# SSD mixer: the block-to-block half of the token mixing moved from per-head matrices to one factored matmul per group

A Trainium2 kernel in raw Bass, reviewed for correctness before it was run.

## The reference

~~~python
import math
import jax
import jax.numpy as jnp
from jax import lax
import numpy as np
D_MODEL = 1024
BATCH = 1
SEQ = 256
DEPTH = 1
N_ATTN_HEADS = 8
HEAD_DIM = 64
D_ATTN = N_ATTN_HEADS * HEAD_DIM
ROT_DIM = HEAD_DIM // 4
ROPE_THETA = 500000.0
MOBA_BLOCK = 256
MOBA_TOPK = 3
MOBA_Q_CHUNK = 32
N_SSM_HEADS = 16
SSM_HEAD_DIM = 64
D_SSM = N_SSM_HEADS * SSM_HEAD_DIM
SSM_GROUPS = 2
SSM_HEADS_PER_GROUP = N_SSM_HEADS // SSM_GROUPS
D_STATE = 128
CONV_K = 4
SSD_CHUNK = 256
D_CONV = D_SSM + 2 * SSM_GROUPS * D_STATE
DT_MIN = 0.001
DT_MAX = 0.1
D_MIX = D_ATTN + D_SSM
D_IN_PROJ = 3 * D_ATTN + D_SSM + D_CONV + N_SSM_HEADS
SPLIT_POINTS = (D_ATTN, 2 * D_ATTN, 3 * D_ATTN, 3 * D_ATTN + D_SSM, 3 * D_ATTN + D_SSM + D_CONV)
D_FF = 2816
FFN_RESIDUAL_WEIGHT = 0.5
EPS = 1e-6
kernel_name = "hymba_moba_ssd_macaron_layer"
def rms_norm(x, w):
    xf = x.astype(jnp.float32)
    y = xf * lax.rsqrt(jnp.mean(xf * xf, axis=-1, keepdims=True) + EPS)
    return (y * w.astype(jnp.float32)).astype(x.dtype)
def swiglu(h, w1, w3, w2):
    return (jax.nn.silu(h @ w1) * (h @ w3)) @ w2
def pad_seq(t, axis, multiple):
    pad = (-t.shape[axis]) % multiple
    widths = [(0, 0)] * t.ndim
    widths[axis] = (0, pad)
    return jnp.pad(t, widths)
def rotary_tables(seq_len):
    inv_freq = ROPE_THETA ** (-jnp.arange(0, ROT_DIM, 2, dtype=jnp.float32) / ROT_DIM)
    ang = jnp.arange(seq_len, dtype=jnp.float32)[:, None] * inv_freq[None, :]
    return jnp.cos(ang), jnp.sin(ang)
def partial_rotary(t, cos, sin):
    half = ROT_DIM // 2
    tf = t[..., :ROT_DIM].astype(jnp.float32)
    r1, r2 = tf[..., :half], tf[..., half:]
    rot = jnp.concatenate([r1 * cos - r2 * sin, r2 * cos + r1 * sin], axis=-1)
    return jnp.concatenate([rot.astype(t.dtype), t[..., ROT_DIM:]], axis=-1)
def moba_attention(q, k, v):
    Bn, Hn, S, Dh = q.shape
    q, k, v = (pad_seq(t, 2, MOBA_BLOCK) for t in (q, k, v))
    S_pad = q.shape[2]
    nb = S_pad // MOBA_BLOCK
    topk = min(MOBA_TOPK, nb)
    kb = k.reshape(Bn, Hn, nb, MOBA_BLOCK, Dh)
    vb = v.reshape(Bn, Hn, nb, MOBA_BLOCK, Dh)
    k_mean = jnp.mean(kb.astype(jnp.float32), axis=3)
    n_chunks = S_pad // MOBA_Q_CHUNK
    q_chunks = jnp.moveaxis(q.reshape(Bn, Hn, n_chunks, MOBA_Q_CHUNK, Dh), 2, 0)
    b_idx = jnp.arange(Bn)[:, None, None, None]
    h_idx = jnp.arange(Hn)[None, :, None, None]
    scale = Dh ** -0.5
    L = MOBA_BLOCK
    def one_chunk(args):
        q_c, c = args
        q_pos = c * MOBA_Q_CHUNK + jnp.arange(MOBA_Q_CHUNK)
        own = (c * MOBA_Q_CHUNK) // MOBA_BLOCK
        gate = jnp.einsum('bhqd,bhnd->bhqn', q_c.astype(jnp.float32), k_mean)
        fully_past = jnp.arange(nb) < own
        gate = jnp.where(fully_past, gate, -jnp.inf)
        top_val, top_idx = lax.top_k(gate, topk)
        valid = jnp.isfinite(top_val)
        k_sel = kb[b_idx, h_idx, top_idx]
        v_sel = vb[b_idx, h_idx, top_idx]
        s_sel = jnp.einsum('bhqd,bhqjld->bhqjl', q_c, k_sel).astype(jnp.float32) * scale
        s_sel = jnp.where(valid[..., None], s_sel, -jnp.inf).reshape(Bn, Hn, MOBA_Q_CHUNK, topk * L)
        k_own = lax.dynamic_index_in_dim(kb, own, axis=2, keepdims=False)
        v_own = lax.dynamic_index_in_dim(vb, own, axis=2, keepdims=False)
        s_own = jnp.einsum('bhqd,bhld->bhql', q_c, k_own).astype(jnp.float32) * scale
        k_pos = own * MOBA_BLOCK + jnp.arange(MOBA_BLOCK)
        s_own = jnp.where(k_pos[None, :] <= q_pos[:, None], s_own, -jnp.inf)
        p = jax.nn.softmax(jnp.concatenate([s_sel, s_own], axis=-1), axis=-1).astype(v.dtype)
        p_sel = p[..., :topk * L].reshape(Bn, Hn, MOBA_Q_CHUNK, topk, L)
        p_own = p[..., topk * L:]
        return (jnp.einsum('bhqjl,bhqjld->bhqd', p_sel, v_sel)
                + jnp.einsum('bhql,bhld->bhqd', p_own, v_own))
    out = lax.map(one_chunk, (q_chunks, jnp.arange(n_chunks)))
    out = jnp.moveaxis(out, 0, 2).reshape(Bn, Hn, S_pad, Dh)
    return out[:, :, :S]
def causal_depthwise_conv(u, w, b):
    C = u.shape[-1]
    y = lax.conv_general_dilated(u, w[:, None, :].astype(u.dtype), window_strides=(1,),
                                 padding=[(CONV_K - 1, 0)],
                                 dimension_numbers=('NWC', 'WIO', 'NWC'),
                                 feature_group_count=C)
    return y + b
def segsum(a):
    T = a.shape[-1]
    cs = jnp.cumsum(a, axis=-1)
    diff = cs[..., :, None] - cs[..., None, :]
    mask = jnp.tril(jnp.ones((T, T), dtype=bool))
    return jnp.where(mask, diff, -jnp.inf)
def ssd_mixer(z, xBC, dt_raw, conv_w, conv_b, dt_bias, A_log, D_skip, norm_w):
    Bn, S, _ = xBC.shape
    G, R, P, N, Lc = SSM_GROUPS, SSM_HEADS_PER_GROUP, SSM_HEAD_DIM, D_STATE, SSD_CHUNK
    xBC = jax.nn.silu(causal_depthwise_conv(xBC, conv_w, conv_b))
    xs, Bm, Cm = jnp.split(xBC, (D_SSM, D_SSM + G * N), axis=-1)
    dt = jax.nn.softplus(dt_raw.astype(jnp.float32) + dt_bias.astype(jnp.float32))
    A = -jnp.exp(A_log.astype(jnp.float32)).reshape(G, R)
    xs, Bm, Cm, dt = (pad_seq(t, 1, Lc) for t in (xs, Bm, Cm, dt))
    S_pad = xs.shape[1]
    nc = S_pad // Lc
    X = xs.reshape(Bn, nc, Lc, G, R, P)
    Bc = Bm.reshape(Bn, nc, Lc, G, N)
    Cc = Cm.reshape(Bn, nc, Lc, G, N)
    dtc = dt.reshape(Bn, nc, Lc, G, R)
    a = jnp.transpose(dtc * A, (0, 3, 4, 1, 2))
    a_cs = jnp.cumsum(a, axis=-1)
    Xdt = X * dtc[..., None]
    decay_in = jnp.exp(segsum(a))
    CB = jnp.einsum('bclgn,bcsgn->bgcls', Cc, Bc)
    y_diag = jnp.einsum('bgrcls,bcsgrp->bclgrp', CB[:, :, None] * decay_in, Xdt)
    decay_states = jnp.exp(a_cs[..., -1:] - a_cs)
    states = jnp.einsum('bclgn,bgrcl,bclgrp->bcgrpn', Bc, decay_states, Xdt)
    states = jnp.concatenate([jnp.zeros_like(states[:, :1]), states], axis=1)
    a_last = jnp.pad(a_cs[..., -1], ((0, 0), (0, 0), (0, 0), (1, 0)))
    decay_chunk = jnp.exp(segsum(a_last))
    states = jnp.einsum('bgrzc,bcgrpn->bzgrpn', decay_chunk, states)[:, :-1]
    y_off = jnp.einsum('bclgn,bcgrpn,bgrcl->bclgrp', Cc, states, jnp.exp(a_cs))
    y = y_diag + y_off + X * D_skip.astype(jnp.float32).reshape(G, R)[:, :, None]
    y = y.reshape(Bn, S_pad, D_SSM)[:, :S]
    y = y * jax.nn.silu(z.astype(jnp.float32))
    y = rms_norm(y.reshape(Bn, S, G, D_SSM // G), norm_w.reshape(G, D_SSM // G))
    return y.reshape(Bn, S, D_SSM).astype(z.dtype)
def setup_inputs(seed: int = 0) -> dict:
    key = jax.random.key(seed)
    ks = jax.random.split(key, 20)
    f32 = jnp.float32
    def normal(k, shape, scale):
        return jax.random.normal(k, shape, f32) * scale
    def gain(k, shape):
        return 1.0 + 0.02 * jax.random.normal(k, shape, f32)
    dt_init = jnp.exp(jax.random.uniform(ks[9], (DEPTH, N_SSM_HEADS), f32,
                                         math.log(DT_MIN), math.log(DT_MAX)))
    return {
        "x": normal(ks[0], (BATCH, SEQ, D_MODEL), 1.0),
        "ffn1_norm": gain(ks[1], (DEPTH, D_MODEL)),
        "ffn1_w1": normal(ks[2], (DEPTH, D_MODEL, D_FF), D_MODEL ** -0.5),
        "ffn1_w3": normal(ks[3], (DEPTH, D_MODEL, D_FF), D_MODEL ** -0.5),
        "ffn1_w2": normal(ks[4], (DEPTH, D_FF, D_MODEL), D_FF ** -0.5),
        "mix_norm": gain(ks[5], (DEPTH, D_MODEL)),
        "w_in": normal(ks[6], (DEPTH, D_MODEL, D_IN_PROJ), D_MODEL ** -0.5),
        "conv_w": normal(ks[7], (DEPTH, CONV_K, D_CONV), CONV_K ** -0.5),
        "conv_b": normal(ks[8], (DEPTH, D_CONV), 0.01),
        "dt_bias": dt_init + jnp.log(-jnp.expm1(-dt_init)),
        "A_log": jnp.log(jax.random.uniform(ks[10], (DEPTH, N_SSM_HEADS), f32, 1.0, 16.0)),
        "D_skip": 1.0 + 0.1 * jax.random.normal(ks[11], (DEPTH, N_SSM_HEADS), f32),
        "attn_out_norm": gain(ks[12], (DEPTH, D_ATTN)),
        "ssd_out_norm": gain(ks[13], (DEPTH, D_SSM)),
        "w_out": normal(ks[14], (DEPTH, D_MIX, D_MODEL), D_MIX ** -0.5),
        "ffn2_norm": gain(ks[15], (DEPTH, D_MODEL)),
        "ffn2_w1": normal(ks[16], (DEPTH, D_MODEL, D_FF), D_MODEL ** -0.5),
        "ffn2_w3": normal(ks[17], (DEPTH, D_MODEL, D_FF), D_MODEL ** -0.5),
        "ffn2_w2": normal(ks[18], (DEPTH, D_FF, D_MODEL), D_FF ** -0.5),
        "final_norm": gain(ks[19], (D_MODEL,)),
    }
def reference(x, ffn1_norm, ffn1_w1, ffn1_w3, ffn1_w2, mix_norm, w_in, conv_w, conv_b,
              dt_bias, A_log, D_skip, attn_out_norm, ssd_out_norm, w_out,
              ffn2_norm, ffn2_w1, ffn2_w3, ffn2_w2, final_norm):
    Bn, S, _ = x.shape
    cos, sin = rotary_tables(S)
    def heads(t):
        return t.reshape(Bn, S, N_ATTN_HEADS, HEAD_DIM).transpose(0, 2, 1, 3)
    for l in range(DEPTH):
        h = rms_norm(x, ffn1_norm[l])
        x = x + FFN_RESIDUAL_WEIGHT * swiglu(h, ffn1_w1[l], ffn1_w3[l], ffn1_w2[l])
        h = rms_norm(x, mix_norm[l])
        proj = h @ w_in[l]
        q, k, v, z, xBC, dt_raw = jnp.split(proj, SPLIT_POINTS, axis=-1)
        attn = moba_attention(partial_rotary(heads(q), cos, sin),
                              partial_rotary(heads(k), cos, sin), heads(v))
        attn = rms_norm(attn.transpose(0, 2, 1, 3).reshape(Bn, S, D_ATTN), attn_out_norm[l])
        ssd = ssd_mixer(z, xBC, dt_raw, conv_w[l], conv_b[l], dt_bias[l], A_log[l],
                        D_skip[l], ssd_out_norm[l])
        x = x + jnp.concatenate([attn, ssd], axis=-1) @ w_out[l]
        h = rms_norm(x, ffn2_norm[l])
        x = x + FFN_RESIDUAL_WEIGHT * swiglu(h, ffn2_w1[l], ffn2_w3[l], ffn2_w2[l])
    return rms_norm(x, final_norm)
_drawn_inputs = setup_inputs
def setup_inputs(seed=0):
    import zlib
    import numpy as np
    out = dict(_drawn_inputs(seed))
    spreads = {}
    factors = {'ffn1_norm': 4.797,
     'conv_b': 7.336,
     'attn_out_norm': 6.924,
     'ssd_out_norm': 4.88,
     'ffn2_norm': 8.0,
     'final_norm': 2.846}
    for name, (base, spread) in spreads.items():
        noise = np.random.default_rng([zlib.crc32(name.encode()), seed]).standard_normal(out[name].shape)
        drawn = base * np.exp(spread * noise) if base else spread * noise
        out[name] = jnp.asarray(drawn.astype(out[name].dtype))
    for name, factor in factors.items():
        out[name] = (out[name] * factor).astype(out[name].dtype)
    return out
~~~

## The kernel before

This version passed the check below.

Parts that the change does not touch are left out, as marked.

~~~python
from contextlib import ExitStack
import numpy as np
import concourse.bass as bass
from concourse import mybir
P = 128
SEQ, D, F = 256, 1024, 2816
TT = SEQ // P
KD = D // P
HEADS, HD, ROT = 8, 64, 16
D_ATTN = HEADS * HD
SH, SP_, GROUPS = 16, 64, 2
D_SSM = SH * SP_
N_STATE, TAPS = 128, 4
D_CONV = D_SSM + 2 * GROUPS * N_STATE
D_IN = 3 * D_ATTN + D_SSM + D_CONV + SH
D_MIX = D_ATTN + D_SSM
CT = D_CONV // P
EPS = 1e-6
THETA = 500000.0
MASKED = -(2.0 ** 99)
RAW_SLOTS, HALF_SLOTS = 3, 6
HALF = 1024
FT = F // P
FI = FT // 2
WIDE_FROM = 2
DOWN_ORDER = (1, 2, 4, 6, 5, 7, 3)
DOWN_PARTS = (4, 5, 5, 7)
PAIRS = FI - 1
LAST_PAIR = FI - 1
MIX_UNIT0 = 3 * FI
CONV_ORDER = (8, 9, 10, 11, 0, 1, 2, 3, 4, 5, 6, 7)
CHUNKS = ("z0", "q", "k", "z1", "v")
M_CHUNK = {"z0": 0, "q": 16, "k": 20, "z1": 24, "v": 28}
M_CONV, M_OUT = 4, 32
CHUNK_COL = {"q": 0, "k": D_ATTN, "v": 2 * D_ATTN, "z0": 3 * D_ATTN, "z1": 3 * D_ATTN + 512}
OUT_ROWS = (4, 5, 6, 7, 8, 9, 10, 11, 0, 1, 2, 3)
MIX_HALVES = 12 + 4 * len(CHUNKS) + 12
MIX_UNITS = MIX_HALVES // 2
MIX_HALF0 = 4 * FI
MIX_SLOT = (4, 3, 2, 5, 0, 1)
FFN_SLOT = ((0, 1, 3, 5), (0, 1, 2, 5))
SPLIT_LEFT, SPLIT_REST = 4, (2, 3)
# ... lines 43 to 46 left out
P_BANK = {1: 4, 2: 0, 3: 1, 4: 2, 5: 5, 6: 6, 7: 7}
GU_BANK = 3
C_ID, C_TRI, C_COS, C_SIN, C_SEL, C_AHEAD, C_END = 0, 128, 384, 416, 448, 464, 720
LEAST = -3.0e38
DT_ROWS = 3 * SH
# ... lines 52 to 67 left out
def build(nc, x_in, w1s, w3s, w2s, norms, w_in, conv_w, conv_b, dt_bias, A_log, D_skip,
          attn_norm, ssd_norm, w_out, consts, out):
    f32, f32r = mybir.dt.float32, mybir.dt.float32r
    ALU, ACT, AX = mybir.AluOpType, mybir.ActivationFunctionType, mybir.AxisListType
    with ExitStack() as ctx:
        def sb(name, shape, dtype=f32):
            return ctx.enter_context(nc.sbuf_tensor(name, shape, dtype))
        def sem(name):
            return ctx.enter_context(nc.semaphore(name))
# ... lines 77 to 86 left out
        ROW = 96
# ... lines 88 to 98 left out
        cs_heads = nc.dram_tensor("cs_heads", (SH, SEQ), f32, kind="Internal").ap()
# ... lines 100 to 104 left out
        with ExitStack() as ahead_of_kv:
            odd_hi = ahead_of_kv.enter_context(nc.sbuf_tensor("odd_hi", [P, 2, HALF], f32r))
# ... lines 107 to 110 left out
        with ExitStack() as mixer:
            xbc, qT, kT = (mixer.enter_context(nc.sbuf_tensor(name, shape, f32)) for name, shape in (
# ... lines 113 to 115 left out
        with ExitStack() as ahead_of_sums:
            odd_lo = ahead_of_sums.enter_context(nc.sbuf_tensor("odd_lo", [P, 2, HALF], f32r))
# ... lines 118 to 145 left out
        bank = ctx.enter_context(nc.psum_tensor("bank", [P, 8, 512], f32))
        G_BANK, U_BANK = 4, 5
        PAIR_T_BANK = 6
        T_BANKS = (6, 7)
# ... lines 150 to 241 left out
        cs_tok_ready = sem("cs_tok_ready")
        csT_done = sem("csT_done")
        csT_ready = sem("csT_ready")
        cs_stored = sem("cs_stored")
        cs_loaded = [sem(f"cs_loaded{j}") for j in range(4)]
        tap_ready = sem("tap_ready")
        taps_done = sem("taps_done")
        xbc_ready = sem("xbc_ready")
        cb_done = sem("cb_done")
        cb_ready = sem("cb_ready")
        cb_masked = sem("cb_masked")
        xT_done = sem("xT_done")
        x_tok_ready = sem("x_tok_ready")
        skip_ready = sem("skip_ready")
        proj_out = sem("proj_out")
        decay_arg = sem("decay_arg")
        decay_ready = sem("decay_ready")
        m_ready = sem("m_ready")
        y_done = sem("y_done")
        y_added = sem("y_added")
        gated = sem("gated")
        rotated = sem("rotated")
        qkT_done = sem("qkT_done")
        qkT_ready = sem("qkT_ready")
        scores_done = sem("scores_done")
        max_ready = sem("max_ready")
        probs_ready = sem("probs_ready")
        probsT_done = sem("probsT_done")
        probsT_ready = sem("probsT_ready")
        pv_done = sem("pv_done")
        out_stored = sem("out_stored")
        block = ctx.enter_context(nc.Block())
        def cs_row(h):
            if h < 8:
                return norm_w[:, h // 4, (h % 4) * SEQ:(h % 4 + 1) * SEQ]
            t, c = h % 4 // 2, h % 2 * SEQ
            return normed[:, t, c:c + SEQ] if h < 12 else z_silu[:, t, 512 + c:512 + c + SEQ]
        def cols_half(t, half):
            return t.rearrange("p (k f) -> p k f", k=KD)[:, :, half * P:(half + 1) * P]
        def by_tile(t):
            return t.rearrange("p (k f) -> p k f", k=KD)
        def ffn_half(n, i, odd, kind):
            r = raw[:, (FFN_UNIT0[n] + kind) % RAW_SLOTS, :]
            return 4 * i + (FFN_HALF0[n] + 2 * odd + kind), FFN_SLOT[n][first_even(n, i, odd) + kind], cols_half(r, odd)
        def first_even(n, i, odd):
            return 2 if (n, odd) == (1, 0) and isinstance(i, int) and i == 0 else 2 * odd
        def odd_src(kind):
            return ffn_half(1, 0, 1, kind)[2]
        def w2_raw(n, odd):
            return raw_odd if odd else raw[:, (FFN_UNIT0[n] + 2) % RAW_SLOTS, :]
        def w2_blocks(n, odd):
            return w2_raw(n, odd).rearrange("p (b c) -> p b c", b=4)
        def w2_wait(eng, n, i, odd):
            if odd:
                eng.wait_ge(raw_odd_loaded, i * 8 + (8 + 8 * PAIRS * n))
            else:
# ... lines 298 to 309 left out
        def ffn_load(eng, n, i, kind):
            s = (FFN_UNIT0[n] + kind) % RAW_SLOTS
            dst = raw[:, s, :]
            src = (w1s, w3s)[kind][n].rearrange("(k p) f -> p k f", p=P)[:, :, bass.ts(i, 2 * P)]
            eng.dma_start(dst.rearrange("p (k f) -> p k f", k=KD), src).then_inc(raw_loaded[s], 16)
        def mix_load(eng, u):
            s = (MIX_UNIT0 + u) % RAW_SLOTS
# ... lines 317 to 325 left out
            else:
                r = OUT_ROWS[2 * (u - M_OUT // 2)]
                src = w_out.rearrange("(t p) d -> p t d", p=P)[:, r:r + 2, :]
                dst = dst.rearrange("p (t d) -> p t d", t=2)
            eng.dma_start(dst, src).then_inc(raw_loaded[s], 16)
        @block.sync
        def _(sp):
# ... lines 333 to 350 left out
            def gate_up_loads(n, i):
                for kind in range(2):
                    if n or not isinstance(i, int) or i > 1:
                        sp.wait_ge(half_ready, 4 * i + (FFN_HALF0[n] - 4 + 2 + kind + 1))
                    ffn_load(sp, n, i, kind)
            def w2_load(n, i, odd, wait=True):
                if wait:
                    sp.wait_ge(corner_ready, i + (PAIRS * n - 1))
# ... lines 359 to 397 left out
            for t, c in ((0, 1), (0, 0), (1, 0)):
# ... lines 399 to 402 left out
                cols = slice(c * 512, (c + 1) * 512)
                sp.dma_start(out[t * P:(t + 1) * P, cols], normed[:, t, cols]).then_inc(out_stored, 16)
            sp.wait_ge(out_stored, 16 * 2 * TT)
        @block.gpsimd
        def _(pool):
            steps = [0]
            def step(ins):
                steps[0] += 1
                ins.then_inc(pool_step, 1)
                pool.wait_ge(pool_step, steps[0])
            pool.memset(cs_rows[:, :, :], 0.0).then_inc(zeros_ready, 1)
# ... lines 414 to 545 left out
        def _(act):
# ... lines 547 to 676 left out
            def copy_halves(n, i, odd, kind):
# ... lines 678 to 683 left out
                act.activation(halves[:, kind, :, :].rearrange("p j l -> p (j l)"), bank[:, GU_BANK, :],
                               ACT.Copy).then_inc(halves_copied, 1)
            def silu_sum(n, i, odd):
                act.wait_ge(halves_added, wide_tile(n, i, odd) + 1)
                act.activation(silu_g, silu_g, ACT.Silu).then_inc(silu_ready, 1)
            def product_hi(n, i, odd, cols=SEQ):
                if odd == 0:
                    act.wait_ge(first_products, PAIRS * n + i)
                act.wait_ge(gu_ready, looped(n, i, odd) + 1)
                act.activation(gu_hi[:, odd, 0:cols], gu[:, odd, 0:cols], ACT.Copy).then_inc(gu_hi_ready, 1)
            def ffn_step(n, i, parity):
                copy_halves(n, i, 0, 0)
# ... lines 696 to 722 left out
            def pair_silu(n, t):
                act.wait_ge(pair_done, 2 * n + t + 1)
                g = bank[:, t, :].rearrange("p (j c) -> p j c", j=2)[:, :, 0:P]
                dst = z_silu[:, t, 0:2 * P].rearrange("p (j c) -> p j c", j=2)
                act.activation(dst, g, ACT.Silu).then_inc(pair_silu_ready, 1)
            def first_pair(n):
                left_hi(n, 0, 0)
# ... lines 730 to 750 left out
                act.activation(gu_hi[:, :, :], both, ACT.Copy)
                act.activation(gu, both, ACT.Copy).then_inc(pair_copied, 1)
                ffn_hi(n, 1, 1, 1)
            def second_pair(n):
# ... lines 755 to 789 left out
            act.wait_ge(params_loaded, 16 * 6)
            act.activation(wdt_parts[:, :, 0:SH], wdt[:, :, :], ACT.Copy).then_inc(wdt_hi_ready, 1)
            act.activation(wdt_parts[:, :, SH:2 * SH], wdt[:, :, :], ACT.Copy).then_inc(wdt_hi_ready, 1)
            mix_hi(2)
            mix_hi(3)
# ... lines 795 to 804 left out
            act.activation(conv_p[:, :, :], bank[:, G_BANK, 0:(TAPS + 1) * CT].rearrange("p (k c) -> p k c", c=CT),
                           ACT.Copy).then_inc(conv_p_ready, 1)
            def chunk_out(c, t, func, dst):
                if c == "z0" and t == 0:
                    act.wait_ge(z0_first, 1)
                else:
                    act.wait_ge(half_used, M_CHUNK[c] + 4)
                act.activation(dst[:, t, :], bank[:, chunk_bank(c) + t, :], func).then_inc(proj_out, 1)
            def first_tap(j):
                act.wait_ge(half_used, M_CONV + j + 1)
                if j == 0:
                    act.wait_ge(conv_p_ready, 1)
                if j >= 4:
                    act.wait_ge(xbc_ready, j - 3)
                c = CONV_ORDER[j]
                act.activation(conv_acc[:, j % 4, :], bank[:, conv_bank(j), 0:SEQ], ACT.Identity,
                               bias=conv_p[:, TAPS, c:c + 1], scale=conv_p[:, TAPS - 1, c:c + 1]).then_inc(tap_ready, 1)
            def conv_silu(j):
                act.wait_ge(taps_done, j + 1)
                act.activation(xbc[:, CONV_ORDER[j], :], conv_acc[:, j % 4, :], ACT.Silu).then_inc(xbc_ready, 1)
            def x_tok_out(j):
                for t in range(TT):
                    act.wait_ge(xT_done, TT * j + t + 1)
                    act.activation(x_tok[:, t, j * 512:(j + 1) * 512], bank[:, 6 + t, :], ACT.Copy).then_inc(x_tok_ready, 1)
            def decay_exp(h0):
                if h0 % 4 == 0:
                    act.wait_ge(cs_loaded[h0 // 4], 16)
                for h in (h0, h0 + 1):
                    if h >= 2:
                        act.wait_ge(m_ready, 2 * (h - 1))
                    for s, (a, b) in enumerate(((0, 256), (256, 384))):
                        act.activation(decay[:, h % 2, a:b], cs_row(h)[:, s * P:], ACT.Relu,
                                       bias=dts[:, 7, s, h:h + 1], scale=-1.0).then_inc(decay_arg, 1)
                for h in (h0, h0 + 1):
                    act.wait_ge(decay_arg, 2 * (h + 1))
                    act.activation(decay[:, h % 2, :], decay[:, h % 2, :], ACT.Exp, scale=-1.0).then_inc(decay_ready, 1)
            def square_mix(col, first_col, count):
                for t in range(TT):
                    act.wait_ge(gated, count + t + 1)
                    act.activation(conv_acc[:, 2 * t:2 * t + 2, :],
                                   normed[:, t, first_col:first_col + 512].rearrange("p (a b) -> p a b", a=2), ACT.Square,
                                   accum_out=sumsq[:, 0, col + t:col + t + 1]).then_inc(sq_ready, 1)
            def qkT_out(dst, bank0, count):
                for t in range(TT):
                    act.wait_ge(qkT_done, count + t + 1)
                    act.activation(dst[:, :, t * P:(t + 1) * P], bank[:, bank0 + t, :].rearrange("p (k c) -> p k c", k=4),
                                   ACT.Copy).then_inc(qkT_ready, 1)
            def softmax_exp(h):
                act.wait_ge(max_ready, h + 1)
                for t, (a, b) in enumerate(((0, 128), (128, 384))):
                    act.activation(probs[h % 4][:, a:b], probs[h % 4][:, a:b], ACT.Exp,
                                   bias=row_bias[:, h, t:t + 1], scale=HD ** -0.5,
                                   accum_out=row_sum[:, t, h:h + 1]).then_inc(probs_ready, 1)
            def probsT_out(h):
                act.wait_ge(probsT_done, h + 1)
                act.activation(probsT[:, h, :], bank[:, probs_bank(h), 0:384], ACT.Copy).then_inc(probsT_ready, 1)
            for t in range(TT):
                chunk_out("z0", t, ACT.Silu, z_silu[:, :, 0:512])
# ... lines 863 to 867 left out
            for m in range(5, MIX_HALVES):
# ... lines 869 to 889 left out
                if m == 6:
                    act.wait_ge(dt_arg, 1)
                    act.activation(dts[:, 2, :, :], dts[:, 1, :, :], ACT.Exp).then_inc(dt_exp, 1)
                    act.activation(dts[:, 3, 0, :], alog16, ACT.Exp).then_inc(neg_a_ready, 1)
                if 7 <= m < 19:
                    conv_silu(m - 7)
                if m == 13:
                    for g in range(GROUPS):
                        act.wait_ge(cb_done, g + 1)
                        act.activation(cb[:, g, :], bank[:, 4 + g, 0:384], ACT.Copy).then_inc(cb_ready, 1)
                if m == 17:
                    x_tok_out(0)
                if m == 19:
                    act.activation(no_use[:, :], minus_half[:, :], ACT.Exp)
                    x_tok_out(1)
                if 20 <= m < 28:
                    decay_exp(2 * (m - 20))
                if m == 20:
                    for t in range(TT):
                        chunk_out("q", t, ACT.Copy, q_tok)
                if m == 24:
                    for t in range(TT):
                        chunk_out("k", t, ACT.Copy, k_tok)
                if m == 23:
                    qkT_out(qT, 2, 0)
                if m == 26:
                    square_mix(4, D_ATTN, 0)
                if m == 27:
                    qkT_out(kT, 0, TT)
                if m == 28:
                    for t in range(TT):
                        hT_hi_part(8 + t + 1, 4 + t, 8, t)
                    for t in range(TT):
                        chunk_out("z1", t, ACT.Silu, z_silu[:, :, 512:1024])
                if m == 30:
                    square_mix(6, D_ATTN + 512, 2)
                if m == 35:
# ... lines 927 to 937 left out
            for kind in range(2):
                act.wait_ge(pv_done, HEADS)
                act.activation(by_tile(odd_hi[:, kind, :]), odd_src(kind), ACT.Copy).then_inc(hi_ready, 1)
            square_x(2, 0, 0)
            square_x(2, 0, 1)
# ... lines 943 to 957 left out
            act.wait_ge(last_out, 1)
            act.dma_start(out[P:2 * P, 512:1024], normed[:, 1, 512:1024]).then_inc(out_stored, 16)
        @block.vector
        def _(dve):
            steps = [0]
            def step(ins):
                steps[0] += 1
                ins.then_inc(dve_step, 1)
                dve.wait_ge(dve_step, steps[0])
            def split_lo(half, columns):
# ... lines 968 to 970 left out
                if columns:
                    hi, lo = by_tile(hi), by_tile(lo)
                dve.tensor_tensor(lo, src, hi, ALU.subtract).then_inc(half_ready, 1)
            def ffn_lo(n, i, odd, kind):
                split_lo(ffn_half(n, i, odd, kind), True)
            def odd_split_lo(kind):
                dve.wait_ge(hi_ready, ffn_half(1, 0, 1, kind)[0] + 1)
                dve.tensor_tensor(by_tile(odd_lo[:, kind, :]), odd_src(kind), by_tile(odd_hi[:, kind, :].bitcast(f32)),
                                  ALU.subtract).then_inc(half_ready, 1)
            def mix_lo(m):
                split_lo(mix_half(m), by_columns(m))
            def update_x(n, t, c):
# ... lines 983 to 991 left out
                dve.scalar_tensor_tensor(xs, bank[:, 2 * t + c, :], 1.0 if n == 2 else 0.5, xs,
                                         ALU.mult, ALU.add).then_inc(x_ready, 1)
            def update_last():
                dve.wait_ge(fold_sum, 8)
                for j in range(2):
                    dve.wait_ge(acc_ready, 12 + j)
                    cols = slice(512 + j * SEQ, 512 + (j + 1) * SEQ)
                    xs = x[:, 1, cols]
                    dve.scalar_tensor_tensor(xs, bank[:, P_BANK[1] if j else 3, 0:SEQ], 0.5, xs, ALU.mult, ALU.add).then_inc(x_ready, 1)
            def scale_both(n, t):
                norm_half(n, t, 0).then_inc(scaled_left, 1)
                norm_half(n, t, 1).then_inc(scaled_right, 1)
            def first_weigh(t):
                dve.wait_ge(norm_spread, 1)
                left = slice(0, 512)
                dve.tensor_tensor(normed[:, t, left], x[:, t, left], bank[:, 2, :], ALU.mult).then_inc(first_weighed, 1)
            def rows_lo(odd, kind, low):
                slot, order = ffn_half(0, 0, odd, kind)[1], 2 * odd + kind + 1
# ... lines 1010 to 1012 left out
            def weigh_x(n, t, c):
# ... lines 1014 to 1016 left out
                cols = slice(c * 512, (c + 1) * 512)
                dve.tensor_tensor(normed[:, t, cols], x[:, t, cols], norm_w[:, n % 2, cols], ALU.mult).then_inc(weighed, 1)
            def scale_left(n, t):
                dve.wait_ge(weighed, weighed_count(n, t) - 1)
# ... lines 1021 to 1030 left out
            def hT_lo_part(count, bank_n, row, t):
                dve.wait_ge(hT_hi_ready, count)
                part = slice(t * P, (t + 1) * P)
                dve.tensor_tensor(hT_lo[:, row:row + 4, part],
                                  bank[:, bank_n, :].rearrange("p (k c) -> p k c", k=4),
                                  hT_hi[:, row:row + 4, part].bitcast(f32), ALU.subtract).then_inc(hT_ready, 1)
            def norm_lo(n, t):
                for j in range(2):
# ... lines 1039 to 1042 left out
            def left_sums(n, i, odd):
                p, w = PAIRS * n + i, w2_blocks(n, odd)
                w2_wait(dve, n, i, odd)
                if not (isinstance(p, int) and p == 0):
                    dve.wait_ge(sums_ready, p)
                dve.tensor_tensor(w2_sum[:, T1:T3 + 1, :], w[:, 1:4:2, :], w[:, 0:2, :], ALU.subtract).then_inc(sum_done, 1)
            def middle_sum(n, i, odd):
                p, w = PAIRS * n + i, w2_blocks(n, odd)
                dve.wait_ge(sum_done, p * 3 + 1)
                dve.tensor_tensor(w2_sum[:, T2, :], w[:, 3, :], w2_sum[:, T1, :], ALU.subtract).then_inc(sum_done, 1)
            def pair_sum4(n, i, odd):
                p = PAIRS * n + i
# ... lines 1055 to 1057 left out
                dve.tensor_tensor(w2_sum[:, T4, :], w2_blocks(n, odd)[:, 2, :], w2_sum[:, T2, :],
                                  ALU.subtract).then_inc(sum_done, 1)
            def operand_sums(n, i):
                p = PAIRS * n + i
# ... lines 1062 to 1192 left out
            def first_pair(n):
# ... lines 1194 to 1213 left out
                dve.wait_ge(pair_copied, n + 1)
                dve.tensor_tensor(gu_lo[:, :, :], gu, gu_hi[:, :, :].bitcast(f32), ALU.subtract).then_inc(gu_split, 2)
                ffn_lo(n, 1, 1, 1)
                operand_sums(n, 0)
# ... lines 1218 to 1241 left out
            def first_square():
                right = slice(512, 1024)
                dve.wait_ge(x_loaded[1], 16)
                dve.tensor_tensor_reduce(x_tok[:, 0, right], x[:, 0, right], x[:, 0, right], 1.0 / D, EPS,
                                         ALU.mult, ALU.add, sumsq[:, 1, 0:1]).then_inc(sq_ready, 1)
            def first_right(t):
                right = slice(512, 1024)
# ... lines 1249 to 1288 left out
            dve.tensor_tensor(wdt_parts[:, :, 2 * SH:], wdt[:, :, :], wdt_parts[:, :, 0:SH].bitcast(f32),
                              ALU.subtract).then_inc(wdt_ready, 1)
            mix_lo(4)
            mix_lo(5)
            v = dts[:, 0, :, :]
            def softplus_argument():
                dve.wait_ge(dt_done, 1)
                step(dve.tensor_copy(v, bank[:, 6, 0:TT * SH].rearrange("p (t h) -> p t h", t=TT)))
                dve.scalar_tensor_tensor(dts[:, 1, :, :], v, -1.0, v, ALU.mult, ALU.min).then_inc(dt_arg, 1)
            def atanh_argument():
                e, w, p = (dts[:, j, :, :] for j in (2, 4, 5))
# ... lines 1300 to 1303 left out
            def cumsum_out():
                dve.wait_ge(cs_done, 1)
                cs = bank[:, 6, 0:TT * SH].rearrange("p (t h) -> p t h", t=TT)
                dve.tensor_copy(cs_rows[:, :, 0:SH], cs).then_inc(cs_tok_ready, 1)
                dve.tensor_copy(dts[:, 7, :, :], cs).then_inc(cs_tok_ready, 1)
            def cumsum_T_out():
                dve.wait_ge(csT_done, 1)
                dve.tensor_copy(csT[:, :], bank[0:SH, 7, 0:SEQ]).then_inc(csT_ready, 1)
            def conv_taps(j0):
                dve.wait_ge(tap_ready, j0 + 2)
                done = {}
                for s in (1, 2, 3):
                    for j in (j0, j0 + 1):
                        acc, u, c = conv_acc[:, j % 4, :], bank[:, conv_bank(j), :], CONV_ORDER[j]
                        if s > 1:
                            dve.wait_ge(dve_step, done[j])
                        ins = dve.scalar_tensor_tensor(acc[:, s:SEQ], u[:, 0:SEQ - s],
                                                       conv_p[:, TAPS - 1 - s, c:c + 1], acc[:, s:SEQ],
                                                       ALU.mult, ALU.add)
                        if s < 3:
                            steps[0] += 1
                            ins.then_inc(dve_step, 1)
                            done[j] = steps[0]
                        else:
                            ins.then_inc(taps_done, 1)
            def weigh(h):
                g = h // 8
                if h == 0:
                    dve.wait_ge(cb_masked, 2)
                if h >= 2:
                    dve.wait_ge(y_done, h - 1)
                dve.wait_ge(decay_ready, h + 1)
                for s, (a, b) in enumerate(((0, 256), (256, 384))):
                    dve.scalar_tensor_tensor(mix_m[:, h % 2, a:b], cb[:, g, a:b], dts[:, 6, s, h:h + 1],
                                             decay[:, h % 2, a:b], ALU.mult, ALU.mult).then_inc(m_ready, 1)
            def ssd_add(g):
                cols = slice(D_ATTN + 512 * g, D_ATTN + 512 * (g + 1))
                dve.wait_ge(y_done, 8 * (g + 1))
                dve.wait_ge(skip_ready, 4)
                for t in range(TT):
                    dve.tensor_tensor(normed[:, t, cols], bank[:, 6 + t, :], normed[:, t, cols], ALU.add).then_inc(y_added, 1)
            def ssd_gate(g):
                cols = slice(D_ATTN + 512 * g, D_ATTN + 512 * (g + 1))
                for t in range(TT):
                    dve.wait_ge(y_added, 2 * g + t + 1)
                    dve.wait_ge(proj_out, 8 if g else 2)
                    dve.tensor_tensor(normed[:, t, cols], normed[:, t, cols], z_silu[:, t, 512 * g:512 * (g + 1)],
                                      ALU.mult).then_inc(gated, 1)
            def mix_scale(col, cols, count):
                dve.wait_ge(mix_w_loaded, 32)
                for t in range(TT):
                    dve.wait_ge(rstd_ready, count + t + 1)
                    dve.scalar_tensor_tensor(normed[:, t, cols], normed[:, t, cols], rstd[:, col + t:col + t + 1],
                                             mix_w[:, cols], ALU.mult, ALU.mult).then_inc(scaled, 1)
            def score_max(h):
                dve.wait_ge(scores_done, h + 1)
                if h >= 4:
                    dve.wait_ge(probsT_done, h - 3)
                s, kept = bank[:, score_bank(h), :], probs[h % 4]
# ... lines 1363 to 1379 left out
            for m in range(5, MIX_HALVES):
# ... lines 1381 to 1388 left out
                if m == 29:
                    for h in range(4):
                        score_max(h)
                for split in splits(m):
                    mix_lo(split)
                if m in (30, 31):
                    score_max(2 * (m - 28))
                    score_max(2 * (m - 28) + 1)
                if m < 18 and m % 2 == 0:
                    conv_taps(m - 6)
                if m == 7:
                    atanh_argument()
                if m == 13:
                    cumsum_out()
                    cumsum_T_out()
                if 20 <= m < 28 and m != 24:
                    weigh(2 * (m - 20))
                    weigh(2 * (m - 20) + 1)
                if m == 25:
                    ssd_gate(0)
                if m == 27:
                    mix_scale(4, slice(D_ATTN, D_ATTN + 512), 4)
                if m == 29:
                    ssd_gate(1)
                if m == 32:
                    mix_scale(6, slice(D_ATTN + 512, D_MIX), 6)
                if m == 35:
                    for t in range(TT):
                        hT_lo_part(10 + t + 1, 4 + t, 0, t)
                    attention_out()
                if m == 37:
                    mix_scale(8, slice(0, D_ATTN), 8)
                if m == 39:
                    for t in range(TT):
                        hT_lo_part(12 + t + 1, 4 + t, 4, t)
                if m == 40:
                    for kind in range(2):
# ... lines 1426 to 1452 left out
        def _(pe):
            def three(dst, lhs, rhs, start, stop):
                pe.matmul(dst, lhs[0], rhs[0], start=start, stop=False, skip_group_check=True)
                pe.matmul(dst, lhs[0], rhs[1], start=False, stop=False, skip_group_check=True)
# ... lines 1457 to 1461 left out
            def tok(t):
                return slice(t * P, (t + 1) * P)
            def columns_product(slot, dst, part=slice(0, SEQ), tiles=range(KD)):
                for k in tiles:
                    last = three(dst[:, part], w_cols(slot, k), hT(k, part), k == 0, k == KD - 1)
# ... lines 1467 to 1479 left out
            def down_first(n, i):
# ... lines 1481 to 1485 left out
                product(n, 2, start, False)
                product(n, 4, start, False).then_inc(first_products, 1)
            def down_second(n, i):
                p, start, stop = PAIRS * n + i + 1, isinstance(i, int) and i == 0, isinstance(i, int) and i == PAIRS - 1
# ... lines 1490 to 1492 left out
                for j in (6, 5, 7):
                    last = product(n, j, start, stop)
                    if stop:
                        last.then_inc(last_products, 1)
                product(n, 3, start, False).then_inc(second_products, 1)
            def down_last(n):
                pe.wait_ge(last_ready, 2 * n + 2)
# ... lines 1500 to 1596 left out
            def ffn(n):
# ... lines 1598 to 1605 left out
                else:
                    pe.wait_ge(half_ready, h0 + 2)
                    pair_product(n, 0, 0)
                    pe.wait_ge(half_ready, h0 + 4)
                    pair_product(n, 0, 1, range(KD // 2))
                    norm_transposes(2 * n, 1)
# ... lines 1612 to 1636 left out
            def spread_norm():
# ... lines 1638 to 1640 left out
                for c in range(2):
                    pe.matmul(bank[:, 2 + c, :], ones_rows, norm_rows[:, c * 512:(c + 1) * 512],
                              start=True, stop=True).then_inc(norm_spread, 1)
            warm_up()
            spread_norm()
# ... lines 1646 to 1671 left out
            def cumsum():
# ... lines 1673 to 1675 left out
                pe.matmul(bank[:, 6, SH:2 * SH], tri[:, P:SEQ], a[:, 0, :], start=True, stop=False)
                pe.matmul(bank[:, 6, SH:2 * SH], tri[:, 0:P], a[:, 1, :], start=False, stop=True).then_inc(cs_done, 1)
            def cumsum_T():
                pe.wait_ge(cs_tok_ready, 2)
# ... lines 1680 to 1682 left out
            def cb_products():
                pe.wait_ge(xbc_ready, 4)
                for g in range(GROUPS):
                    b, c = xbc[:, 8 + g, :], xbc[:, 10 + g, :]
                    pe.matmul(bank[:, 4 + g, 0:SEQ], b[:, 0:P], c, start=True, stop=True)
                    pe.matmul(bank[:, 4 + g, SEQ:SEQ + P], b[:, P:SEQ], c[:, P:SEQ], start=True, stop=True).then_inc(cb_done, 1)
            def x_transposes(j):
                pe.wait_ge(xbc_ready, 4 + 4 * (j + 1))
                if j == 1:
                    pe.wait_ge(x_tok_ready, 2)
                else:
                    pe.wait_ge(csT_ready, 1)
# ... lines 1695 to 1727 left out
                if m == M_CHUNK["k"]:
                    pe.wait_ge(taps_done, 12)
                if m == M_CHUNK["z1"]:
                    pe.wait_ge(qkT_ready, 2)
                if m == M_CHUNK["v"]:
                    pe.wait_ge(qkT_ready, 4)
                chunk_part(m, 0)
                if m in (30, 31):
                    scores(2 * (m - 28))
                chunk_part(m, 1).then_inc(half_used, 1)
            def ssd_out(h):
                pe.wait_ge(m_ready, 2 * (h + 1))
                if h == 0:
                    pe.wait_ge(x_tok_ready, 4)
                if h == 8:
                    pe.wait_ge(y_added, 2)
                m, c, o = mix_m[:, h % 2, :], slice(h * SP_, (h + 1) * SP_), slice((h % 8) * SP_, (h % 8 + 1) * SP_)
                pe.matmul(bank[:, 6, o], m[:, 0:P], x_tok[:, 0, c], start=True, stop=True)
                pe.matmul(bank[:, 7, o], m[:, P:SEQ], x_tok[:, 0, c], start=True, stop=False)
                pe.matmul(bank[:, 7, o], m[:, SEQ:SEQ + P], x_tok[:, 1, c], start=False, stop=True).then_inc(y_done, 1)
            def mix_transposes(count, col, free, free_count):
                pe.wait_ge(free, free_count)
                for t in range(TT):
                    pe.wait_ge(scaled, count + t + 1)
                    transpose_rows(t, col, 4 + t)
            def qk_transposes(tensor, bank0, count):
                pe.wait_ge(rotated, count)
                for t in range(TT):
                    for k in range(4):
                        last = pe.transpose(bank[:, bank0 + t, k * P:(k + 1) * P], tensor[:, t, k * P:(k + 1) * P], ident)
                    last.then_inc(qkT_done, 1)
            def scores(h0):
                if h0 == 0:
                    pe.wait_ge(qkT_ready, 4)
                    pe.wait_ge(hT_ready, 10)
                elif h0 == 2:
                    pe.wait_ge(proj_out, 8)
                else:
                    pe.wait_ge(probsT_ready, h0 - 2)
                p, heads = h0 // 2, [(h, slice(HD * (h % 2), HD * (h % 2 + 1))) for h in (h0, h0 + 1)]
                for h, r in heads:
                    pe.matmul(bank[:, score_bank(h), 0:P], qT[r, p, 0:P], kT[r, p, 0:P], start=True, stop=True)
                for h, r in heads:
                    pe.matmul(bank[:, score_bank(h), P:P + SEQ], qT[r, p, P:SEQ], kT[r, p, :],
                              start=True, stop=True).then_inc(scores_done, 1)
            def probs_transposes(h):
                pe.wait_ge(probs_ready, 2 * (h + 1))
# ... lines 1775 to 1780 left out
            def pv(h):
# ... lines 1782 to 1787 left out
                pe.matmul(bank[:, 7, c], pt[:, P:SEQ], v_tok[:, 0, c], start=True, stop=False)
                pe.matmul(bank[:, 7, c], pt[:, SEQ:SEQ + P], v_tok[:, 1, c], start=False, stop=True).then_inc(pv_done, 1)
            def out_part(j, t, c):
                slot = mix_half(M_OUT + j)[1]
# ... lines 1792 to 1826 left out
            for m in range(M_CONV, M_OUT + 8):
                if m < M_CONV + CT:
                    conv_half(m - M_CONV)
                elif m < M_OUT:
                    chunk_half(m)
                else:
                    out_half(m - M_OUT)
                if m == 4:
                    dt_transposes()
                if m == 12:
                    cumsum()
                    cb_products()
                if m == 13:
                    cumsum_T()
                if m == 16:
                    x_transposes(0)
                if m == 18:
                    x_transposes(1)
                if 20 <= m < 28:
                    ssd_out(2 * (m - 20))
                    ssd_out(2 * (m - 20) + 1)
                if m == 22:
                    qk_transposes(q_tok, 2, 2)
                if m == 26:
                    qk_transposes(k_tok, 0, 4)
                if m == 27:
                    mix_transposes(0, D_ATTN, cb_ready, 2)
                if 29 <= m < 32:
                    probs_transposes(2 * (m - 29))
                    probs_transposes(2 * (m - 29) + 1)
                if m == 28:
                    scores(0)
                    scores(2)
                if m == 32:
                    probs_transposes(6)
                    probs_transposes(7)
                    for h in range(4):
                        pv(h)
                if m == 33:
                    pv(4)
                    pv(5)
                if m == 34:
                    pv(6)
                    pv(7)
                    mix_transposes(2, D_ATTN + 512, probsT_ready, HEADS)
# ... lines 1872 to 1907 left out
_INS = ["x", "ffn1_norm", "ffn1_w1", "ffn1_w3", "ffn1_w2", "mix_norm", "w_in", "conv_w", "conv_b",
        "dt_bias", "A_log", "D_skip", "attn_out_norm", "ssd_out_norm", "w_out",
        "ffn2_norm", "ffn2_w1", "ffn2_w3", "ffn2_w2", "final_norm"]
def kernel(**inputs):
# ... lines 1912 to 1915 left out
    for name in _INS + ["shape_constants"]:
# ... lines 1917 to 1923 left out
        t[name] = nc.dram_tensor(f"in_{name}", a.shape, mybir.dt.from_np(a.dtype), kind="ExternalInput").ap()
    out = nc.dram_tensor("out_x", (SEQ, D), mybir.dt.float32, kind="ExternalOutput").ap()
# ... lines 1926 to 1932 left out
~~~

## The change

The second token block's dependence on the first used to cost, for every head, an extra 128 columns of decay, an extra weighted block and an extra matmul. The change factors that decay at position 127: tokens of the first block are scaled by exp(cs[127] − cs[s])·dt into `cross_x`, and one 512-column matmul per group with the shared `cb` block replaces eight small ones. The result is scaled per row by exp(cs[l] − cs[127]) and added to `normed` before `ssd_add`. ScalarE, VectorE and TensorE each do less work per head, and six new semaphores order the stages.

~~~diff
--- before.py
+++ after.py
@@ -256,8 +256,14 @@
         proj_out = sem("proj_out")
         decay_arg = sem("decay_arg")
         decay_ready = sem("decay_ready")
         m_ready = sem("m_ready")
+        cross_arg = sem("cross_arg")
+        cross_exp = sem("cross_exp")
+        cross_weight_ready = sem("cross_weight_ready")
+        cross_x_ready = sem("cross_x_ready")
+        cross_done = sem("cross_done")
+        cross_added = sem("cross_added")
         y_done = sem("y_done")
         y_added = sem("y_added")
         gated = sem("gated")
         rotated = sem("rotated")
@@ -275,8 +281,14 @@
             if h < 8:
                 return norm_w[:, h // 4, (h % 4) * SEQ:(h % 4 + 1) * SEQ]
             t, c = h % 4 // 2, h % 2 * SEQ
             return normed[:, t, c:c + SEQ] if h < 12 else z_silu[:, t, 512 + c:512 + c + SEQ]
+        def cs_turns():
+            for h0, place in ((0, norm_w[:, :, :]), (8, normed[:, :, 0:512]), (12, z_silu[:, :, 512:1024])):
+                rows = place.rearrange("p t (h l) -> p t h l", l=SEQ)
+                yield slice(h0, h0 + (4 if h0 else 8)), rows[:, :, :, P - 1]
+        def cross_x(g):
+            return xbc[:, 2 * g:2 * g + 2, :].rearrange("p c l -> p (c l)")
         def cols_half(t, half):
             return t.rearrange("p (k f) -> p k f", k=KD)[:, :, half * P:(half + 1) * P]
         def by_tile(t):
             return t.rearrange("p (k f) -> p k f", k=KD)
@@ -831,14 +843,27 @@
                     act.wait_ge(cs_loaded[h0 // 4], 16)
                 for h in (h0, h0 + 1):
                     if h >= 2:
                         act.wait_ge(m_ready, 2 * (h - 1))
-                    for s, (a, b) in enumerate(((0, 256), (256, 384))):
-                        act.activation(decay[:, h % 2, a:b], cs_row(h)[:, s * P:], ACT.Relu,
+                    for s in range(TT):
+                        own = slice(s * P, (s + 1) * P)
+                        act.activation(decay[:, h % 2, own], cs_row(h)[:, own], ACT.Relu,
                                        bias=dts[:, 7, s, h:h + 1], scale=-1.0).then_inc(decay_arg, 1)
                 for h in (h0, h0 + 1):
                     act.wait_ge(decay_arg, 2 * (h + 1))
-                    act.activation(decay[:, h % 2, :], decay[:, h % 2, :], ACT.Exp, scale=-1.0).then_inc(decay_ready, 1)
+                    both = decay[:, h % 2, 0:SEQ]
+                    act.activation(both, both, ACT.Exp, scale=-1.0).then_inc(decay_ready, 1)
+            def cross_decays():
+                act.wait_ge(cross_arg, 6)
+                act.activation(dts[:, 0, :, :], dts[:, 0, :, :], ACT.Exp).then_inc(cross_exp, 1)
+            def cross_weigh(g):
+                act.wait_ge(cross_weight_ready, 1)
+                act.wait_ge(x_tok_ready, 4)
+                for h in range(8 * g, 8 * g + 8):
+                    o = slice((h - 8 * g) * SP_, (h - 8 * g + 1) * SP_)
+                    ins = act.activation(cross_x(g)[:, o], x_tok[:, 0, h * SP_:(h + 1) * SP_], ACT.Copy,
+                                         scale=dts[:, 1, 0, h:h + 1])
+                ins.then_inc(cross_x_ready, 1)
             def square_mix(col, first_col, count):
                 for t in range(TT):
                     act.wait_ge(gated, count + t + 1)
                     act.activation(conv_acc[:, 2 * t:2 * t + 2, :],
@@ -904,8 +929,11 @@
                     x_tok_out(1)
                 if 20 <= m < 28:
                     decay_exp(2 * (m - 20))
                 if m == 20:
+                    cross_decays()
+                if m in (21, 23):
+                    cross_weigh((m - 21) // 2)
                     for t in range(TT):
                         chunk_out("q", t, ACT.Copy, q_tok)
                 if m == 24:
                     for t in range(TT):
@@ -1332,16 +1360,38 @@
                     dve.wait_ge(cb_masked, 2)
                 if h >= 2:
                     dve.wait_ge(y_done, h - 1)
                 dve.wait_ge(decay_ready, h + 1)
-                for s, (a, b) in enumerate(((0, 256), (256, 384))):
-                    dve.scalar_tensor_tensor(mix_m[:, h % 2, a:b], cb[:, g, a:b], dts[:, 6, s, h:h + 1],
-                                             decay[:, h % 2, a:b], ALU.mult, ALU.mult).then_inc(m_ready, 1)
+                for s in range(TT):
+                    own = slice(s * P, (s + 1) * P)
+                    dve.scalar_tensor_tensor(mix_m[:, h % 2, own], cb[:, g, 2 * s * P:(2 * s + 1) * P], dts[:, 6, s, h:h + 1],
+                                             decay[:, h % 2, own], ALU.mult, ALU.mult).then_inc(m_ready, 1)
+            def cross_arguments():
+                for j in range(4):
+                    dve.wait_ge(cs_loaded[j], 16)
+                for heads, turn in cs_turns():
+                    before, after = (dts[:, 7, s, heads].rearrange("p (t h) -> p t h", t=TT) for s in range(TT))
+                    dst = [dts[:, 0, s, heads].rearrange("p (t h) -> p t h", t=TT) for s in range(TT)]
+                    dve.tensor_tensor(dst[0], turn, before, ALU.subtract).then_inc(cross_arg, 1)
+                    dve.tensor_tensor(dst[1], after, turn, ALU.subtract).then_inc(cross_arg, 1)
+            def cross_weight():
+                dve.wait_ge(cross_exp, 1)
+                dve.tensor_tensor(dts[:, 1, 0, :], dts[:, 0, 0, :], dts[:, 6, 0, :], ALU.mult).then_inc(cross_weight_ready, 1)
+            def cross_add(g):
+                dve.wait_ge(cross_done, g + 1)
+                dve.wait_ge(skip_ready, 4)
+                for h in range(8):
+                    o = slice(h * SP_, (h + 1) * SP_)
+                    y = normed[:, 1, D_ATTN + 512 * g:D_ATTN + 512 * (g + 1)][:, o]
+                    dve.scalar_tensor_tensor(y, bank[:, 4 + g, o], dts[:, 0, 1, 8 * g + h:8 * g + h + 1], y,
+                                             ALU.mult, ALU.add).then_inc(cross_added, 1)
             def ssd_add(g):
                 cols = slice(D_ATTN + 512 * g, D_ATTN + 512 * (g + 1))
                 dve.wait_ge(y_done, 8 * (g + 1))
                 dve.wait_ge(skip_ready, 4)
                 for t in range(TT):
+                    if t:
+                        dve.wait_ge(cross_added, 8 * g + 8)
                     dve.tensor_tensor(normed[:, t, cols], bank[:, 6 + t, :], normed[:, t, cols], ALU.add).then_inc(y_added, 1)
             def ssd_gate(g):
                 cols = slice(D_ATTN + 512 * g, D_ATTN + 512 * (g + 1))
                 for t in range(TT):
@@ -1403,8 +1453,14 @@
                     cumsum_T_out()
                 if 20 <= m < 28 and m != 24:
                     weigh(2 * (m - 20))
                     weigh(2 * (m - 20) + 1)
+                if m == 19:
+                    cross_arguments()
+                if m == 20:
+                    cross_weight()
+                if m in (23, 26):
+                    cross_add((m - 23) // 3)
                 if m == 25:
                     ssd_gate(0)
                 if m == 27:
                     mix_scale(4, slice(D_ATTN, D_ATTN + 512), 4)
@@ -1742,10 +1798,12 @@
                 if h == 8:
                     pe.wait_ge(y_added, 2)
                 m, c, o = mix_m[:, h % 2, :], slice(h * SP_, (h + 1) * SP_), slice((h % 8) * SP_, (h % 8 + 1) * SP_)
                 pe.matmul(bank[:, 6, o], m[:, 0:P], x_tok[:, 0, c], start=True, stop=True)
-                pe.matmul(bank[:, 7, o], m[:, P:SEQ], x_tok[:, 0, c], start=True, stop=False)
-                pe.matmul(bank[:, 7, o], m[:, SEQ:SEQ + P], x_tok[:, 1, c], start=False, stop=True).then_inc(y_done, 1)
+                pe.matmul(bank[:, 7, o], m[:, P:SEQ], x_tok[:, 1, c], start=True, stop=True).then_inc(y_done, 1)
+            def ssd_cross(g):
+                pe.wait_ge(cross_x_ready, g + 1)
+                pe.matmul(bank[:, 4 + g, :], cb[:, g, P:SEQ], cross_x(g), start=True, stop=True).then_inc(cross_done, 1)
             def mix_transposes(count, col, free, free_count):
                 pe.wait_ge(free, free_count)
                 for t in range(TT):
                     pe.wait_ge(scaled, count + t + 1)
@@ -1844,14 +1902,16 @@
                     x_transposes(1)
                 if 20 <= m < 28:
                     ssd_out(2 * (m - 20))
                     ssd_out(2 * (m - 20) + 1)
+                if m in (22, 25):
+                    ssd_cross((m - 22) // 3)
                 if m == 22:
                     qk_transposes(q_tok, 2, 2)
                 if m == 26:
                     qk_transposes(k_tok, 0, 4)
                 if m == 27:
-                    mix_transposes(0, D_ATTN, cb_ready, 2)
+                    mix_transposes(0, D_ATTN, cross_added, 16)
                 if 29 <= m < 32:
                     probs_transposes(2 * (m - 29))
                     probs_transposes(2 * (m - 29) + 1)
                 if m == 28:
~~~

## The check

The check is the build for the chip, then a run in the instruction-level simulator with its race detector on. The run must end, and the outputs must be finite and agree with the reference within bounds. The ways it can end:

A. it passes
B. a data race: two accesses to the same memory (SBUF, PSUM or DRAM) that nothing orders, a PSUM bank conflict among them
C. a semaphore race: a wait that different increments can meet, or an increment or clear that is not ordered with a wait and can change what the wait sees
D. deadlock or hang: instructions wait on each other for ever, whether the build finds the cycle, the simulator stops, or the run times out
E. NaN or inf turns up in an output or on the way
F. wrong values: finite, but they differ from the reference by more than the check allows
G. a read of memory that was never written or still holds another tile's data, or an access out of bounds
H. the build refuses the kernel: no space, an operand or instruction that the hardware rules do not allow, or a check of the builder such as low-precision accumulation
I. the chip stops the program with an error

## The review, before the run

**Algebra and layout: safe.** `cs_turns` views the three homes of the cs rows as `[P, t, h, 256]` and takes column 127. This gives heads 0–7, 8–11 and 12–15, the same mapping as `cs_row`. Both exponents are at most 0, so nothing overflows. In `weigh`, `2 * s * P` picks `cb` columns 0:128 and 256:384, the two diagonal blocks. `cb[:, g, P:SEQ]` is the off-diagonal block, with s on partitions.

**Counts of the new semaphores: safe.**
- `cross_arg` gets 3 × 2 = 6, and the wait is 6.
- `cross_exp` and `cross_weight_ready` each get 1.
- `cross_x_ready` and `cross_done` reach g + 1.
- `cross_added` gets 8 per group. `ssd_add` waits for 8g + 8 and `mix_transposes` for 16.
- `decay_arg` and `m_ready` still get two per head.

**Progress of the cross path: no cycle found.** DVE m=19 arguments lead to ACT m=20 exp, DVE m=20 weight, ACT m=21 `cross_weigh(0)`, PE m=22 `ssd_cross(0)` and DVE m=23 `cross_add(0)`. Group 1 follows the same order at 23, 25 and 26.

**Buffers of the cross path: safe.**
- `cross_x` overwrites `xbc` tiles 0–3 only after `x_tok_ready` 4, so their transposes are over.
- Banks 4 and 5 were emptied into `cb` before, and `mix_transposes` now waits for `cross_added`.
- The cs rows in `z_silu` are read by DVE before `cross_arg` 6, and ACT waits for that long before it writes z1.

**ACT loop around m = 20: least trust.** The old text was `if m == 20:` followed by the loop over `chunk_out("q", t, ACT.Copy, q_tok)`. The new lines sit between that condition and its body. `if m == 20:` now owns only `cross_decays()`, and the q loop has become part of `if m in (21, 23):`. The q chunk is therefore copied out at m=21 and again at m=23.

The second copy is ordered only by `act.wait_ge(half_used, M_CHUNK[c] + 4)`, which is 20 and was met long ago. It rewrites `q_tok`.

By then `q_tok` is in use. The rotation produces `rotated`, and PE at m=22 runs `qk_transposes(q_tok, 2, 2)`, which reads `q_tok` and writes banks 2 and 3. The bank waits around the chunks (k waits only for `taps_done`, z1 for `qkT_ready` 2) imply that q was accumulated in banks 2 and 3. The second copy then also reads PSUM that PE is rewriting.

ACT first waits for `qkT_done` in `qkT_out(qT, 2, 0)`, later in the m=23 trip. The m=23 `decay_exp(6)` waits for `m_ready` 10 and 12, which come from heads 4 and 5. PE needs the same `m_ready` 12 for `ssd_out(5)`, before it reaches the transposes. Nothing visible puts ACT's second write after PE's reads, or after the rotation.

The extra copy also shifts `proj_out`, whose totals were z0 2, q 4, k 6, z1 8, v 10. They become z0 2, q 4, q again 6, k 8, z1 10, v 12.
- `dve.wait_ge(proj_out, 8 if g else 2)` in `ssd_gate(1)` now passes after k, so it no longer covers ACT's write of z1 into `z_silu`.
- `pe.wait_ge(proj_out, 8)` in `scores(2)` loses its meaning in the same way.
- A k rotation waiting for 6 would start before `k_tok` is written.

All `proj_out` increments come from ACT in order, so this is not a semaphore race. Extra increments release waits early, so a hang is unlikely. Values would be wrong as well, but the race detector should speak first, on the m=23 copy against the rotation or the transposes.

**Operands.** `ACT.Copy` with a `[P, 1]` scale and `scalar_tensor_tensor` with one PSUM input look legal.

Chances: A 2, B 86, C 3, D 3, E 1, F 2, G 1, H 2, I 0.

Forecast: B.

## The result

The version failed with a data race.

~~~text
PsumBankConflict: PSUM bank conflict (core 0): Activation READ(bank) and the earlier PE WRITE(bank) both use PSUM bank 2, partitions 0-31, and nothing orders them: the earlier instruction is PE instruction #1564 and engine Activation is only synchronized with PE instructions through #1543. Two engines may not access one 2048-byte PSUM bank within the same 32-partition quadrant at the same time, reads included and whether or not their bytes overlap (here partitions 0-127 on PE and 0-127 on Activation): the bank is one single-ported RAM per partition and the hardware does not arbitrate. On trn2 the NEFF runs to completion and NRT reports TRAINIUM_NC_ERROR_TYPE_PSUM_COLLISION (NRT_EXEC_COMPLETED_WITH_ERR, code 1004), a colliding read can return corrupted data and a colliding Activation or DVE write is mostly dropped; measured for every pairing of a PE write, an Activation read or write and a DVE read or write in one block, clean across quadrants and across banks. Order the two with a semaphore wait, or put them on different banks. (neuron-cc's scheduler fences such pairs, in a pass concourse does not run; Tile serializes the accesses to each PSUM bank.)
Prior Instruction I-3731 :  PE Matmult out=[dt.float32@bank_set+1408:[[4096, 128], [1, 128]]] in=[dt.float32@cst_set:[[720, 128], [1, 128]], dt.float32@q_tok_set+384:[[1024, 128], [1, 128]]] start_tensor_calc=True stop_tensor_calc=True is_transpose=True tile_size=(128, 128) tile_position=(0, 0)  update:S[qkT_done]++1
Current Instruction I-967 : ACT Activation wait:S[half_used]>=20 out=[dt.float32@q_tok_set:[[1024, 128], [1, 512]]] in=[dt.float32@bank_set+1024:[[4096, 128], [1, 512]], 0, 1, 0] func=ActivationFunctionType.Copy  update:S[proj_out]++1
~~~

## The repair

A later version passed the same check. Against the failing version:

~~~diff
--- before.py
+++ after.py
@@ -927,18 +927,19 @@
                 if m == 19:
                     act.activation(no_use[:, :], minus_half[:, :], ACT.Exp)
                     x_tok_out(1)
                 if 20 <= m < 28:
                     decay_exp(2 * (m - 20))
                 if m == 20:
                     cross_decays()
                 if m in (21, 23):
                     cross_weigh((m - 21) // 2)
+                if m == 20:
                     for t in range(TT):
                         chunk_out("q", t, ACT.Copy, q_tok)
                 if m == 24:
                     for t in range(TT):
                         chunk_out("k", t, ACT.Copy, k_tok)
                 if m == 23:
                     qkT_out(qT, 2, 0)
                 if m == 26:
                     square_mix(4, D_ATTN, 0)
~~~

## Why

**The lines.** Before the change, `if m == 20:` in the ScalarE loop owned the two q copies, `chunk_out("q", t, ACT.Copy, q_tok)`. The change put three lines between that condition and its body. `if m == 20:` now owns only `cross_decays()`, and the q loop has become part of `if m in (21, 23):`, behind `cross_weigh((m - 21) // 2)`. The q chunk is copied out at m = 21 and again at m = 23.

**The message, decoded.** The array `bank` has 512 elements per bank.
- The ScalarE read at `bank_set+1024` is bank 2, column 0. It goes to `q_tok_set` with `wait:S[half_used]>=20`, which is M_CHUNK["q"] + 4, so it is `chunk_out("q", 0, ...)`.
- The PE write at `bank_set+1408` is bank 2, column 384, read from `q_tok_set+384`. It is the k = 3 transpose of t = 0 in `qk_transposes(q_tok, 2, 2)`, the one that increments `qkT_done`.

So q_tok is transposed back into the bank that q came from, and ScalarE reads that bank once more.

**Why nothing orders them.** At m = 23 `half_used` ≥ 20 constrains nothing new, because the k = 3 transpose comes after half 22 in PE order. `cross_weigh(1)` waits only for `cross_weight_ready` and for ScalarE's own `x_tok_ready`. The strongest visible link to PE is `decay_exp(6)`, which for h = 7 waits for `m_ready` 12. That means `weigh(5)` has run, and it waited for `y_done` 4, the end of `ssd_out(3)` in PE's m = 21 trip. The transposes come in PE's m = 22 trip. The wait for `qkT_done` stands in `qkT_out(qT, 2, 0)`, further down ScalarE's m = 23 trip.

**The numbers fit this trip.** Counting back from #1564:
- four transposes of t = 0 are #1561–1564;
- `ssd_cross(0)` is #1560;
- `ssd_out(4)` and `ssd_out(5)`, two matmuls each, are #1556–1559.

Twelve instructions remain down to #1543. A chunk half of two k tiles, two token tiles and three products is twelve matmuls, which makes #1543 the last matmul of `ssd_out(3)`. The body of `chunk_part` is left out, so the twelve is inferred, as is the assumption that waits are not counted as instructions.

**The repair.** One line, `if m == 20:`, is put back above the `for t in range(TT):` of the q copies. It is the whole repair and every line of it bears on the fault. It gives one copy per token tile, at the old trip, before the rotation and the transposes. It removes the late read of banks 2 and 3 and the second write of `q_tok`. It also brings `proj_out` back to two increments per chunk. This is a cure: the extra instructions are gone, and no wait was added to quiet the detector. All the cross-block code (`cross_arguments`, `cross_weigh`, `ssd_cross`, `cross_add`) is unchanged in the version that passed, so it did not cause this failure.

**Not settled.** The message names one conflict. The extra `proj_out` increments would let the wait of `ssd_gate(1)` for 8 pass after the k copies instead of the z1 copies; that is not run, and other waits may be in the lines left out. ScalarE's write of `q_tok` beside PE's reads of it is also unordered on the visible lines, but was not reported. The waits in front of the rotation are left out.

## On a chip

Yes, where the two accesses overlap in time: the Trainium skill's page "PSUM — Partial Sum Buffer" says that a TensorE write and a ScalarE read in one bank and quadrant raise a collision, end the run with status 1004 and can return wrong data to the reader. Separately, by the code, the surplus `proj_out` increments can let later waits pass before their data is written, which could give wrong values with no error; that is not run.

## The review in hindsight

The review named the cause and the letter. The deciding step was to read the ScalarE hunk by indentation: "`if m == 20:` now owns only `cross_decays()`, and the q loop has become part of `if m in (21, 23):`". It then asked what ordered the m = 23 copy, found `half_used` ≥ 20 already met, and noticed that `qkT_done` is awaited only later in the same trip.

The placement of q in banks 2 and 3 was inferred from the waits around the chunks, and the message confirms it for bank 2. The link through `m_ready` 12 was also right. One more step would have fixed its reach: `weigh(5)` waits for `y_done` 4, so ScalarE knows PE only through `ssd_out(3)`.

The review put the race on `q_tok` first, through the rotation or the transposes, and the PSUM bank second. The detector reported the bank. That does not alter the case.

## What to carry to other kernels

When lines are inserted into a long chain of `if m == ...` blocks, check which condition each following body line now belongs to, and on how many trips it runs. An instruction that runs on an extra trip may keep its old wait, and a counting wait met long ago orders nothing later than the increments it counts: here the copy read a PSUM bank that another engine had since begun to reuse. Recount every semaphore that the moved instruction increments, because surplus increments shift the meaning of waits on it for higher counts.
